# A change to a kernel

A Trainium2 kernel in raw Bass. Each change is traced through the code before it is run; then its result is given, and at the end why.

## The inputs

From the reference program:

~~~python
D_MODEL = 1024
BATCH = 1
SEQ = 512
DEPTH = 1
NSA_HEADS = 8
NSA_KV_GROUPS = 2
NSA_HEAD_DIM = 64
CMP_BLOCK = 32
CMP_STRIDE = 16
CMP_HIDDEN = 128
SEL_BLOCK = 64
SEL_TOPK = 8
WINDOW = 512
Q_BLOCK = 128
GLA_HEADS = 4
GLA_DK = 64
GLA_DV = 128
GLA_CHUNK = 64
GLA_LOWRANK = 16
GLA_TAU = 16.0
D_FF = 2816
EPS = 1e-6
NEG_INF = -1e30
FORCE = 1e9
NSA_Q_W = NSA_HEADS * NSA_HEAD_DIM
NSA_KV_W = NSA_KV_GROUPS * NSA_HEAD_DIM
GLA_K_W = GLA_HEADS * GLA_DK
GLA_V_W = GLA_HEADS * GLA_DV
D_MIX = NSA_Q_W + GLA_V_W
IN_SPLITS = (NSA_Q_W, NSA_KV_W, NSA_KV_W, NSA_KV_W, NSA_KV_W, NSA_KV_W, NSA_KV_W, NSA_HEADS * 3, GLA_K_W, GLA_K_W, GLA_V_W, GLA_V_W, GLA_LOWRANK)
D_IN_PROJ = sum(IN_SPLITS)
D_POOL = D_MODEL
POOL_GROUPS = 4
POOL_GROUP_DIM = D_POOL // POOL_GROUPS
POOL_WINDOWS = (2, 4, 8, 16)
D_MLSTM = D_MODEL
MLSTM_HEADS = 4
HEAD_DIM = D_MLSTM // MLSTM_HEADS
N_DIRS = 2
CONV_WIDTH = 5
CHUNK = 128
N_BRANCHES = 2
NEG_INIT = -1e30
_drawn_inputs = setup_inputs
def setup_inputs(seed=0):
    out = dict(first_inputs(seed))
    for name, value in second_inputs(seed + 1).items():
        if name != "x":
            out[name + "_2"] = value
    return out
def setup_inputs(seed=0):
    import zlib
    import numpy as np
    out = dict(_drawn_inputs(seed))
    spreads = {}
    factors = {'ffn1_norm': 3.915,
     'nsa_pe_k': 64.0,
     'nsa_pe_v': 32.961,
     'gla_norm': 21.793,
     'ffn2_norm': 5.996,
     'conv_qk_b_2': 8.0,
     'b_igate_2': 51.494,
     'nsa_w1_k': 5.354,
     'nsa_w2_k': 5.082}
    for name, (base, spread) in spreads.items():
        noise = np.random.default_rng([zlib.crc32(name.encode()), seed]).standard_normal(out[name].shape)
        drawn = base * np.exp(spread * noise) if base else spread * noise
        out[name] = __import__('jax').numpy.asarray(drawn.astype(out[name].dtype))
    for name, factor in factors.items():
        out[name] = (out[name] * factor).astype(out[name].dtype)
    return out
~~~

## The kernel

This version passes the check below. Parts that the changes do not touch are left out, as marked.

~~~python
from contextlib import ExitStack
import concourse.bass as bass
import numpy as np
from concourse import mybir
F32 = mybir.dt.float32
F32R = mybir.dt.float32r
I32 = mybir.dt.int32
ALU = mybir.AluOpType
ACT = mybir.ActivationFunctionType
AX = mybir.AxisListType
P = 128
T = 512
D = 1024
DC = D // P
TT = T // P
FF = 2816
FT = FF // P
EPS = 1e-6
NEG = -1e30
NH, NG, DH = 8, 2, 64
# ... lines 21 to 26 stand in the diff
NCH = T // MC
VW = MD + 1
Y_FREE = 2
# ... lines 30 to 34 left out
def kept(t):
    return t if t < MT_Q else t - HPG
RING = 3
POOL_ADDS = 6
PV_BANK = 4
# ... lines 40 to 58 left out
U_PA = U_MIX2 + 2
U_OUT = U_PA + 2 * DC
NUNITS = U_OUT + DC
# ... lines 62 to 68 stand in the diff
CONST_COLS = _at
FIRST_CONST = CONSTS["dist"][0]
PARAMS = {}
_at = 0
for _name, _width in (("g_ffn1", DC), ("g_mix", DC), ("g_ffn2", DC), ("g_final", DC), ("g_pre", DC),
                      ("g_post", DC), ("b_a", 2), ("g_gla", 1), ("pool_scale", DC), ("conv_w", 16 * CONV),
                      ("conv_b", 16), ("g_mlstm", DC), ("b_merge", 2 * DC), ("b_if", 1), ("pe", 32),
                      ("w2", 2 * DH), ("w_a2", GH * GDK)):
# ... lines 77 to 79 left out
class Chain:
    def __init__(self, engine, sem):
        self.engine, self.sem, self.n, self.offset = engine, sem, 0, 0
# ... lines 83 to 86 left out
    def enter(self, i, per):
        self.offset, self.per, self.first = i * per, per, self.n
    def leave(self, count):
        assert self.n - self.first == self.per, (self.n - self.first, self.per)
        self.n, self.offset = self.first + count * self.per, 0
def build(nc, dram, out):
    with ExitStack() as ctx:
        def sb(name, shape, dt=F32, scope=ctx):
            return scope.enter_context(nc.sbuf_tensor(name, shape, dt))
        def sem(name):
            return ctx.enter_context(nc.semaphore(name))
        ps = ctx.enter_context(nc.psum_tensor("ps", [P, 8, T], F32))
# ... lines 99 to 104 left out
        scr = sb("scr", [P, DC, T])
# ... lines 106 to 113 left out
        def c_(name):
            at, width = CONSTS[name]
            return const[:, at:at + width]
        def p_(name, a=0, b=None):
            at, width = PARAMS[name]
            return param[:, at + a:at + (width if b is None else b)]
        ident, ones = c_("ident"), c_("ones")
        g_both, g_square = both_col[:, 0:DC], both_col[:, DC:2 * DC]
        def weight(name, c):
            return g_both[:, c:c + 1] if name == "both" else p_(name, c, c + 1)
# ... lines 124 to 129 left out
        mixer = ExitStack()
        own = ExitStack()
        queries = sb("queries", [P, HPG, T], F32, own)
# ... lines 133 to 145 stand in the diff
        prob_t = sb("prob_t", [P, 4, T], F32, mixer)
        bias = sb("bias", [P, NG, T], F32, mixer)
        beyond = sb("beyond", [P, 2, T], F32, mixer)
# ... lines 149 to 157 stand in the diff
        psum_l = sb("psum_l", [P, 2 * RING], F32, mixer)
        decay = sb("decay", [P, 2, T], F32, mixer)
        gv_tok = sb("gv_tok", [P, TT, GH * GDV], F32, mixer)
        intra = sb("intra", [P, 2, 2, P], F32, mixer)
        state = sb("state", [P, 2, 2, GDV], F32, mixer)
        mixer.close()
# ... lines 164 to 194 left out
        m_lo = sb("m_lo", [P, DC, T], F32R, second)
        g_row = sb("g_row", [P, D], F32, second)
        second.close()
# ... lines 198 to 204 stand in the diff
            return proj[:, kept(t), :]
        kst_tok = proj[:, 0:2, :].rearrange("p a t -> p (a t)").rearrange("p (q d) -> p q d", q=TT)
        k_in, q_in = proj[:, kept(MT_GK):kept(MT_GK) + 2, :], proj[:, kept(MT_GQ):kept(MT_GQ) + 2, :]
        o_tok = proj[:, kept(MT_GV):kept(MT_GV) + GH, :]
        square_junk = scr[:, 2 * RING, :]
# ... lines 210 to 212 left out
        yb = scr[:, 0:2, :]
        a_tok, wk_tok, floor_tok = (scr[:, 6 + k // 2, k % 2 * 256:k % 2 * 256 + 256].rearrange("p (c r) -> p c r", c=NCH)
# ... lines 215 to 219 left out
        w1_in = sem("w1_in")
# ... lines 221 to 224 left out
        cmp_pe = sem("cmp_pe")
        gel_done = sem("gel_done")
        kvc_done = sem("kvc_done")
        cexp_ready, cexp_done, cprob_done = sem("cexp_ready"), sem("cexp_done"), sem("cprob_done")
        pct_done = [sem("pct_done_even"), sem("pct_done_odd")]
# ... lines 230 to 234 left out
        z_ready, gln_done, b_done, eb_done = sem("z_ready"), sem("gln_done"), sem("b_done"), sem("eb_done")
# ... lines 236 to 246 left out
        unit_done = sem("unit_done")
# ... lines 248 to 269 left out
        PAIRS = [(j, b, qt) for j in range(HPG) for b in range(2) for qt in range(TT)]
# ... lines 271 to 333 left out
        def _(sp):
# ... lines 335 to 352 left out
            for n, (tt, half) in enumerate(PIECES):
# ... lines 354 to 357 left out
                sp.dma_start(out[tt * P:(tt + 1) * P, half * T:(half + 1) * T], scr[:, n, :]).then_inc(out_sem, 16)
            sp.wait_ge(out_sem, 16 * len(PIECES))
        @block.gpsimd
        def _(pool):
# ... lines 362 to 376 left out
            for tt in range(TT):
                own = o_tok[:, tt, :].rearrange("p (h d) -> p h d", h=GH)
# ... lines 379 to 390 left out
        def _(pe):
# ... lines 392 to 422 left out
            def spread_columns(bank, columns):
                for q in range(TT):
                    mm = nc.tensor.matmul(ps[:, bank, q * P:(q + 1) * P], columns[:, q:q + 1].to_broadcast([P, P]),
                                          ident, start=True, stop=True)
# ... lines 427 to 493 left out
            def project():
                for u in range(MTILES):
# ... lines 496 to 500 left out
                    elif u == 2:
                        row_of_roots(1)
                    elif u == 3:
                        decay_arguments()
                    elif u == 4:
                        turn_gates()
                    elif u == 6:
                        compress(0)
                    elif u == 7:
                        compress(1)
                    elif u == 10:
                        compressed_heads()
                    elif u == 11:
                        turn_state_keys()
                    elif u == 12:
                        compressed_scores()
# ... lines 517 to 529 stand in the diff
                        turn_linear_values(1)
            def decay_arguments():
                pe.wait_ge(proj_done, 2 + MT_GATE + 1)
                r = slice(32, 32 + LOWR)
                for m in range(2):
                    nc.tensor.matmul(ps[:, 6 + m, :], p_("w_a2", m * P, (m + 1) * P)[r], tile_(MT_GATE)[r],
                                     start=True, stop=True).then_inc(z_ready, 1)
            def turn_gates():
                for tt in range(TT):
                    at = slice(tt * P, (tt + 1) * P)
                    mm = nc.tensor.transpose(ps[:, 4, tt * 3 * NH:(tt + 1) * 3 * NH], tile_(MT_GATE)[0:3 * NH, at],
                                             ident[0:3 * NH, 0:3 * NH])
                mm.then_inc(tok_ready, 1)
            def compress(s):
                pe.wait_ge(w1_in, 32)
                pe.wait_ge(rows_done, s + 1)
                for lp in range(CMP_BLOCK // 2):
                    mm = nc.tensor.matmul(ps[:, s, 0:NG * NCMP], w1[:, s, lp, :],
                                          rows[:, s, lp, :, :].rearrange("p g n -> p (g n)"),
                                          start=(lp == 0), stop=(lp == CMP_BLOCK // 2 - 1))
# ... lines 550 to 564 stand in the diff
                    pe.wait_ge(kst_done, m + 1)
                    for tt in range(TT):
                        at = slice(tt * P, (tt + 1) * P)
                        mm = nc.tensor.transpose(ps[:, m, at], gtmp[:, 4 * m, at], ident)
                    mm.then_inc(kst_turned, 1)
            def compressed_scores():
                pe.wait_ge(proj_done, 2 + MT_Q + HPG)
                pe.wait_ge(gln_done, 2)
                pe.wait_ge(kvc_done, 1)
                for qt in range(TT):
                    for h in range(NH):
# ... lines 576 to 582 stand in the diff
                for b, t in enumerate((MT_VS, MT_VW)):
                    pe.wait_ge(proj_done, 2 + t + 1)
                    for tt in range(TT):
# ... lines 586 to 599 stand in the diff
                for tt in range(TT):
                    at = slice(tt * P, (tt + 1) * P)
                    mm = nc.tensor.transpose(ps[:, GV_BANKS[h], at], tile_(MT_GV + h)[:, at], ident)
                mm.then_inc(gv_turned, 1)
            def scores(m):
                j, b, qt = PAIRS[m]
                w = (qt + 1) * P
                for g in range(NG):
                    r = slice(g * DH, (g + 1) * DH)
                    if m >= 1:
                        pe.wait_ge(neg_done, 2 * m - 1 + g)
                    nc.tensor.matmul(ps[:, g, 0:w], queries[r, j, qt * P:(qt + 1) * P],
                                     tile_((MT_KS, MT_KW)[b])[r, 0:w], start=True, stop=True
                                     ).then_inc(score_ready, 1)
            def attention():
                def turn(m):
                    j, b, qt = PAIRS[m]
                    for g in range(NG):
# ... lines 618 to 620 left out
                        for kt in range(qt + 1):
                            at = slice(kt * P, (kt + 1) * P)
                            mm = nc.tensor.transpose(ps[:, 2 + g, at], prob[:, 2 * (m % RING) + g, at], ident)
                        mm.then_inc(turn_ready, 1)
                def values(m):
                    j, b, qt = PAIRS[m]
# ... lines 627 to 629 left out
                    for kt in range(qt + 1):
                        for g in range(NG):
                            mm = nc.tensor.matmul(ps[g * DH:(g + 1) * DH, PV_BANK, qt * P:(qt + 1) * P],
                                                  v_tok[:, kt, b, g * DH:(g + 1) * DH],
                                                  prob_t[:, 2 * (m % 2) + g, kt * P:(kt + 1) * P],
# ... lines 635 to 643 stand in the diff
                    if tt:
                        pe.wait_ge(o_copied, tt)
                    for h, m, half in HEADS_OF:
                        r = slice(half * GDK, (half + 1) * GDK)
# ... lines 648 to 650 left out
                def state_addition(n):
                    if n:
                        pe.wait_ge(state_done, n)
                    tt, ck = n // 2, slice(n % 2 * GC, (n % 2 + 1) * GC)
                    for h, m, half in HEADS_OF:
                        r = slice(half * GDK, (half + 1) * GDK)
                        at = n % 2 * 2 * GDV + m * GDV
                        mm = nc.tensor.matmul(ps[r, ADD_BANK, at:at + GDV],
                                              kst_tok[ck, tt, m * P + half * GDK:m * P + (half + 1) * GDK],
                                              gv_tok[ck, tt, h * GDV:(h + 1) * GDV], start=True, stop=True,
                                              skip_group_check=True)
                    mm.then_inc(add_ready, 1)
                def linear_intra(tt):
                    pe.wait_ge(a_done, tt + 1)
                    for h, m, half in HEADS_OF:
                        at = O_AT + m * P
                        mm = nc.tensor.matmul(ps[:, HALF_BANK + half, at:at + P], intra[:, half, m, :],
                                              gv_tok[:, tt, h * GDV:(h + 1) * GDV], start=(m == 0), stop=False, skip_group_check=True)
                    mm.then_inc(i_used, 1)
                def linear_inter(n):
                    if n:
                        pe.wait_ge(state_done, n)
                        for h, m, half in HEADS_OF:
                            r = slice(half * GDK, (half + 1) * GDK)
                            ck, at = slice(n % 2 * GC, (n % 2 + 1) * GC), O_AT + m * P
                            mm = nc.tensor.matmul(ps[ck, HALF_BANK + half, at:at + P], q_in[r, m, n * GC:(n + 1) * GC],
                                                  state[r, m, n % 2, :], start=False, stop=False,
                                                  skip_group_check=True)
                        mm.then_inc(a_used, 1)
                def linear_turn(tt):
# ... lines 681 to 683 left out
                    for h, m, half in HEADS_OF:
                        at = (2 * half + m) * GDV
                        mm = nc.tensor.transpose(ps[:, GO_BANKS[tt], h * P:(h + 1) * P], o_tok[:, tt, at:at + GDV], ident)
                    mm.then_inc(go_turned, 1)
                def linear(m):
                    tt, step = m // LIN_SLOTS, m % LIN_SLOTS
                    if tt < TT:
                        if step == 0 and tt:
                            state_addition(2 * tt)
                        elif step == 1:
# ... lines 694 to 697 left out
                        elif step == 2:
                            linear_intra(tt)
                            linear_inter(2 * tt)
                        elif step == 3:
# ... lines 702 to 704 left out
                    elif 26 <= m < 26 + TT:
                        linear_turn(m - 26)
                for m in range(NPAIR):
# ... lines 708 to 714 stand in the diff
                    turn(m)
                    if m >= 1:
                        values(m - 1)
                values(NPAIR - 1)
            class Joined:
                def __init__(self, first, second):
                    self.first, self.second = first, second
                def __getitem__(self, at):
                    return (self.first if at[1] < HPG else self.second)[at]
            def to_stream(u0, n, hi, lo, ready):
                def two(i, chunks=None):
                    for j in range(2):
                        pe.wait_ge(x_done, DC * n + 2 * i + j - 1)
                        tile_unit(unit(u0 + j, 2, i), 2 + j, hi, lo, chunks if j == 0 else None, first=HPG)
# ... lines 729 to 734 left out
            def head_values(half):
                for n in range(V_UNITS):
                    u, _, slot = unit(U_VALUES[half] + n)
                    pe.wait_ge(w_lo_done, u + 1)
                    for kk in range(2):
                        k, at = 2 * n + kk, slice(kk * T, (kk + 1) * T)
                        if half == 0:
                            pe.wait_ge(raw_lo_done, DC * 3 + k + 1)
                        for tt in range(TT):
# ... lines 744 to 748 left out
                            tok, acc = slice(tt * P, (tt + 1) * P), ps[:, tt, :]
# ... lines 750 to 755 left out
            def turn_rows():
                pe.wait_ge(row_args, 1)
                pe.wait_ge(row_exp, 1)
                for n, (src, bank) in enumerate(((rows_of[3][0:64], 5), (rows_of[2][0:64], 6), (raw_f, 4))):
                    for c in range(NCH):
                        mm = nc.tensor.transpose(ps[:, bank, c * 64:(c + 1) * 64], src[:, c * MC:(c + 1) * MC],
                                                 ident[0:64, 0:64])
# ... lines 763 to 936 left out
        def _(act):
            def head(un):
# ... lines 939 to 941 left out
                nc.scalar.activation(w_hi[:, slot, :], w_raw[:, slot, :], ACT.Copy).then_inc(w_hi_done, 1)
# ... lines 943 to 946 left out
            def squares(n, lo, hi):
                for c in range(lo, hi):
# ... lines 949 to 952 left out
                    nc.scalar.activation(scr[:, c, :], x[:, c, :], ACT.Square).then_inc(sq_done, 1)
            def raw_head(n, c, gain):
# ... lines 955 to 958 left out
                nc.scalar.activation(h_hi[:, c, :], x[:, c, :], ACT.Copy, scale=weight(gain, c)).then_inc(raw_hi_done, 1)
            def root(n):
                act.wait_ge(ssq_done, n + 1)
                nc.scalar.activation(r_col[:, :], ps[:, 0, 0:TT], ACT.Sqrt, scale=1.0 / D, bias=c_("eps")).then_inc(rms_done, 1)
            def root_row(n):
                act.wait_ge(spread_done, n + 1)
                nc.scalar.activation(r_row[:, :], ps[:, 6 if n == 3 else 1, :], ACT.Copy).then_inc(r_row_done, 1)
            def root_of_both():
                act.wait_ge(ssq_done, 4)
                nc.scalar.activation(x_col[:, :], ps[:, 5, 0:TT], ACT.Sqrt, scale=1.0 / D, bias=c_("eps")).then_inc(rms_done, 1)
                act.wait_ge(mean_done, 1)
                nc.scalar.activation(r_col[:, :], g_col[:, 0:TT], ACT.Sqrt, scale=1.0 / D, bias=c_("eps")).then_inc(rms_done, 1)
            def stream_head(c):
                act.wait_ge(hn_done, c + 1)
                nc.scalar.activation(n_hi[:, c, :], ps[:, STREAM_BANKS[c % 2], :], ACT.Copy).then_inc(hn_hi_done, 1)
            def ffn(u0, n, norm_of, gain):
                def pair(i, first=False):
                    for f in range(2):
# ... lines 977 to 988 left out
                        nc.scalar.activation(hid_hi[:, bass.ds(2 * i + f, 1), :].rearrange("p a t -> p (a t)"),
                                             hid[:, f, :], ACT.Copy).then_inc(hid_hi_done, 1)
# ... lines 991 to 1013 left out
            def project():
                act.wait_ge(unit_done, U_PROJ)
                act.dma_start(w1[:, :, :, :].rearrange("p s l n -> p (s l n)"), dram["w1"]).then_inc(w1_in, 16)
                act.dma_start(cbias[:, :], dram["cbias"]).then_inc(w1_in, 16)
                def take(u):
                    head(unit(U_PROJ + u + 2))
                    if u == 1:
                        root(1)
                    elif u == 2:
                        root_row(1)
                    elif MT_GR < u <= MT_GR + GH:
                        linear_gate(u - 1)
# ... lines 1026 to 1028 left out
                for u in range(MTILES):
                    take(u)
                    if u == 3:
                        duplicate()
                    elif u == 4:
                        decay_arguments()
                    elif u == 5:
                        logarithms()
                    elif u in (6, 7):
                        decays(u - 6)
                    elif u == 8:
                        act.wait_ge(tok_ready, 1)
                        nc.scalar.activation(gate_tok[:, :, :].rearrange("p q c -> p (q c)"), ps[:, 4, 0:TT * 3 * NH],
                                             ACT.Sigmoid).then_inc(gate_done, 1)
# ... lines 1043 to 1058 stand in the diff
                    elif u == 21:
                        linear_values(0)
                        exponent(1)
                        linear_values(1)
            def linear_values(h):
                act.wait_ge(gv_turned, h + 1)
                nc.scalar.activation(gv_tok[:, :, h * GDV:(h + 1) * GDV],
                                     ps[:, GV_BANKS[h], :].rearrange("p (q d) -> p q d", q=TT), ACT.Copy
                                     ).then_inc(gv_copied, 1)
            def duplicate():
                act.wait_ge(proj_done, 2 + 2)
                for s in range(2):
                    for g in range(NG):
                        for half in range(2):
                            act.dma_start(dup[half * DH:(half + 1) * DH, 2 * s + g, :],
                                          tile_(MT_KC + s)[g * DH:(g + 1) * DH]).then_inc(dup_in, 16)
            def decay_arguments():
                for m in range(2):
                    act.wait_ge(z_ready, m + 1)
                    nc.scalar.activation(gtmp[:, 4 * m, :], ps[:, 6 + m, :], ACT.Identity, bias=p_("b_a", m, m + 1))
                    link(nc.scalar.activation(gtmp[:, 4 * m + 1, :], ps[:, 6 + m, :], ACT.Abs, bias=p_("b_a", m, m + 1)))
            def logarithms():
                for m in range(2):
                    link(nc.scalar.activation(gtmp[:, 4 * m + 2, :], gtmp[:, 4 * m + 1, :], ACT.Exp, scale=-1.0))
                for m in range(2):
                    nc.scalar.activation(gtmp[:, 4 * m + 1, :], gtmp[:, 4 * m + 2, :], ACT.Ln, bias=c_("one")
# ... lines 1085 to 1093 left out
            def exponent(m):
                w = (PAIRS[m][2] + 1) * P
                for g in range(NG):
# ... lines 1097 to 1100 left out
            def attention():
                def copy(m):
# ... lines 1103 to 1105 left out
                    for g in range(NG):
                        act.wait_ge(turn_ready, 2 * m + g + 1)
                        nc.scalar.activation(prob_t[:, 2 * (m % 2) + g, 0:w], ps[:, 2 + g, 0:w], ACT.Copy
                                             ).then_inc(prob_t_done, 1)
                def head_of(j):
                    act.wait_ge(oc_done, j + 1)
                    nc.scalar.activation(o_hi[:, j, :], ps[:, PV_BANK, :], ACT.Copy).then_inc(o_hi_done, 1)
# ... lines 1113 to 1122 left out
                def linear_head(h):
                    act.wait_ge(go_done, TT)
                    nc.scalar.activation(h_hi[:, 4 + h, :], gated_v[:, h, :], ACT.Copy).then_inc(go_hi, 1)
# ... lines 1126 to 1183 left out
            def scale_x(c):
                nc.scalar.activation(x[:, c, :], x[:, c, :], ACT.Copy, scale=p_("g_final", c, c + 1)).then_inc(xg_done, 1)
            def gate_logarithms():
# ... lines 1187 to 1191 left out
                nc.scalar.activation(rows_of[1], rows_of[2], ACT.Ln, bias=c_("one")).then_inc(row_l, 1)
            def row_exponentials():
# ... lines 1194 to 1200 left out
                nc.scalar.activation(row_i[0:64, :], raw_i, ACT.Copy).then_inc(row_exp, 1)
            def mlstm(h, units=True, core=True):
                p = h - 1
                def take(j, dst, func):
                    act.wait_ge(unit_done, U_HEADS + HEAD_UNITS * h + j + 1)
                    if dst is None:
                        dst = merged[:, bass.ds(2 * h + j - 4, 1), :].rearrange("p a t -> p (a t)")
                    nc.scalar.activation(dst, ps[:, head_bank(j, core), :], func).then_inc(ev_done, 1)
# ... lines 1209 to 1241 left out
                def y_head():
                    for e in range(2):
                        act.wait_ge(y_done, Y_FREE + 2 * p + e + 1)
                        nc.scalar.activation(y_hi[:, bass.ds(2 * p + e, 1), :].rearrange("p a t -> p (a t)"),
                                             yb[:, e, :], ACT.Copy).then_inc(y_hi_done, 1)
                before = {1: [lambda: decays(0), lambda: decays(1)], 6: [squared, root], HEAD_UNITS: [y_head]}
                for j in range(HEAD_UNITS + 1):
# ... lines 1249 to 1257 left out
                    for i in () if units else GATE_B_AT_ACT[j]:
# ... lines 1259 to 1262 left out
                        nc.scalar.activation(merged[:, i, :], ps[:, i % 2, :], ACT.Sigmoid,
                                             bias=p_("b_merge", DC + i, DC + i + 1)).then_inc(ev_done, 1)
# ... lines 1265 to 1268 left out
            def merge_a():
                with act.Fori(0, DC // 2) as i:
                    for j in range(2):
# ... lines 1272 to 1274 left out
                        nc.scalar.activation(gate[:, j, :], ps[:, 4 + 2 * j, :], ACT.Sigmoid,
                                             bias=p_("b_merge")[:, bass.ds(2 * i + j, 1)]).then_inc(mg_sig, 1)
# ... lines 1277 to 1279 left out
                        nc.scalar.activation(m_hi[:, at, :], merged[:, at, :], ACT.Copy).then_inc(m_hi_done, 1)
            def pooled():
                act.wait_ge(mg_done, DC + 2)
                act.dma_start(inv_count[:, :, :].rearrange("p w t -> p (w t)"), dram["inv_count"]).then_inc(inv_in, 16)
                def pool_head(c):
                    act.wait_ge(pool_done, c + 1)
                    nc.scalar.activation(y_hi[:, c, :], scr[:, c, :], ACT.Copy).then_inc(y_hi_done, 1)
                for j in range(DC):
# ... lines 1288 to 1293 left out
                    nc.scalar.activation(u_pad[:, j % 2, 8:8 + T], ps[:, 2 + j % 2, :], ACT.Copy).then_inc(ev_done, 1)
# ... lines 1295 to 1308 left out
                for n in range(2):
                    head(unit(U_MIX2 + n + 2))
                    for c in range(4 * n, 4 * n + 4):
                        act.wait_ge(y_done, Y_FREE + 2 * MH + c + 1)
                        nc.scalar.activation(y_hi[:, c, :], scr[:, c, :], ACT.Copy).then_inc(y_hi_done, 1)
# ... lines 1314 to 1329 left out
            def first_head(u):
                act.wait_ge(raw_full[u], 16)
                nc.scalar.activation(w_hi[:, u, :], w_raw[:, u, :], ACT.Copy).then_inc(w_hi_done, 1)
# ... lines 1333 to 1359 left out
        def _(dve):
# ... lines 1361 to 1424 left out
            def take(first, end):
                for u in range(first, end):
                    dve.wait_ge(unit_done, U_PROJ + u + 1)
                    if MT_GQ <= u < MT_Q + HPG:
                        dst = queries[:, u - MT_Q, :] if u >= MT_Q else tile_(u)
                        ins = nc.vector.scalar_tensor_tensor(dst, ps[:, project_bank(u), :], DH ** -0.5, r_row[:, :],
                                                             ALU.mult, ALU.mult)
                    else:
                        ins = nc.vector.tensor_tensor(tile_(u), ps[:, project_bank(u), :], r_row[:, :], ALU.mult)
# ... lines 1434 to 1439 stand in the diff
                take(0, 5)
                dve.wait_ge(dup_in, 8 * 16)
                for s in range(2):
                    for half in range(2):
                        r = slice(half * DH, (half + 1) * DH)
                        for part in range(2):
                            tok = dup[r, 2 * s:2 * s + 2, :].rearrange("p g (n c) -> p c g n", c=16)
                            src = tok[:, half:16:2, :, part:part + NCMP]
                            pos = p_("pe", s * 16 + part * 8, s * 16 + part * 8 + 8)[r].unsqueeze(2).unsqueeze(3)
                            ins = nc.vector.tensor_tensor(rows[r, s, part * 8:part * 8 + 8, :, :], src,
                                                          pos.to_broadcast([DH, 8, NG, NCMP]), ALU.add)
                    ins.then_inc(rows_done, 1)
                take(5, 7)
                for m in range(2):
# ... lines 1454 to 1456 left out
                    nc.vector.tensor_tensor_scan(s[3], c_("keep"), s[2], 0.0, ALU.mult, ALU.add).then_inc(b_done, 1)
                take(7, 8)
                for m in range(2):
# ... lines 1460 to 1462 left out
                    last = b3[:, :, GC - 1:GC].to_broadcast([P, T // GC, GC])
                    nc.vector.tensor_tensor(s[2].rearrange("p (n c) -> p n c", c=GC), last, b3, ALU.subtract
                                            ).then_inc(kst_diff, 1)
                take(8, 10)
                for m in range(2):
# ... lines 1468 to 1471 left out
                    dve.wait_ge(eb_done, 2 * m + 2)
                    nc.vector.tensor_tensor(k_in[:, m, :], k_in[:, m, :], s[1], ALU.mult)
# ... lines 1474 to 1481 stand in the diff
                    dve.wait_ge(kst_turned, m + 1)
                    nc.vector.tensor_copy(kst_tok[:, :, m * P:(m + 1) * P],
                                          ps[:, m, :].rearrange("p (q d) -> p q d", q=TT)).then_inc(kst_copied, 1)
                take(12, 13)
                dve.wait_ge(cmp_pe, 4)
                dve.wait_ge(w1_in, 32)
# ... lines 1488 to 1499 stand in the diff
                for b in range(2):
                    dve.wait_ge(tok_ready, 2 + b)
                    nc.vector.tensor_copy(v_tok[:, :, b, :], ps[:, 4 + b, :].rearrange("p (q d) -> p q d", q=TT)
                                          ).then_inc(tok_done, 1)
                take(14, 15)
                dve.wait_ge(gate_done, 1)
                dve.wait_ge(cexp_done, 1)
                chain.link(nc.vector.tensor_reduce(c_sum[:, :], sc3, AX.X, ALU.add))
# ... lines 1508 to 1522 stand in the diff
            def biases(j):
                if j:
                    dve.wait_ge(neg_done, 2 * PER_J * j)
                for g in range(NG):
                    h = j + HPG * g
                    ins = nc.vector.tensor_scalar(bias[:, g, :], c_("dist"), c_("slope")[:, h:h + 1], None, ALU.mult)
                ins.then_inc(bias_done, 1)
                dve.wait_ge(bias_done, j + 1)
            def negative(m):
                j, b, qt = PAIRS[m]
                w = (qt + 1) * P
                for g in range(NG):
# ... lines 1535 to 1541 left out
            def attention():
                def finish(m):
                    j, b, qt = PAIRS[m]
                    w, r = (qt + 1) * P, 2 * (m % RING)
# ... lines 1546 to 1548 left out
                    for g in range(NG):
                        h = j + HPG * g
                        nc.vector.tensor_scalar(prob[:, r + g, 0:w], prob[:, r + g, 0:w], psum_l[:, r + g:r + g + 1],
                                                gate_tok[:, qt, 3 * h + b + 1:3 * h + b + 2], ALU.mult, ALU.mult
                                                ).then_inc(prob_done, 1)
                def tail_of(j):
                    dve.wait_ge(o_hi_done, j + 1)
                    nc.vector.tensor_tensor(o_lo[:, j, :], ps[:, PV_BANK, :], o_hi[:, j, :].bitcast(F32),
                                            ALU.subtract).then_inc(o_lo_done, 1)
                def linear_mask(tt):
# ... lines 1559 to 1561 left out
                    nc.vector.copy_predicated(intra[:, :, :, :],
                                              c_("gmask").bitcast(I32).unsqueeze(1).unsqueeze(1).to_broadcast([P, 2, 2, P]),
                                              ps[:, HALF_BANK:HALF_BANK + 2, 0:O_AT].rearrange("p e (m t) -> p e m t", m=2)).then_inc(a_done, 1)
                def linear_state(n):
# ... lines 1566 to 1570 left out
                    for m in range(2):
# ... lines 1572 to 1575 left out
                        else:
                            end = n * GC + GC - 1
# ... lines 1578 to 1584 left out
                def linear_out(tt):
                    dve.wait_ge(go_turned, tt + 1)
                    dve.wait_ge(gr_done, GH)
                    own = gated_v[:, :, tt * P:(tt + 1) * P]
# ... lines 1589 to 1708 left out
            def mlstm(h, units=True, core=True):
# ... lines 1710 to 1725 left out
                def gate_product(e):
                    dve.wait_ge(ev_done, HEAD_UNITS * h + 6 + e + 3)
                    og = merged[:, bass.ds(2 * h + e, 1), :].rearrange("p a t -> p (a t)")
                    nc.vector.tensor_tensor(og, og, scr[:, 4 + e, :], ALU.mult).then_inc(og_done, 1)
# ... lines 1730 to 1856 left out
            def pooled():
# ... lines 1858 to 1860 left out
                def tail(c, first):
                    dve.wait_ge(y_hi_done, first + c + 1)
                    nc.vector.tensor_tensor(y_lo[:, c, :], scr[:, c, :], y_hi[:, c, :].bitcast(F32), ALU.subtract
                                            ).then_inc(y_lo_done, 1)
                for c in range(DC):
# ... lines 1866 to 1877 left out
                    nc.vector.tensor_tensor(scr[:, c, :], scr[:, c, :], u[:, 8:8 + T], ALU.subtract).then_inc(pool_done, 1)
# ... lines 1879 to 1889 left out
            def output():
                dve.wait_ge(g_row_in, 16)
                dve.wait_ge(xt_done, DC)
                for n, (tt, half) in enumerate(PIECES):
# ... lines 1894 to 1896 left out
                    nc.vector.scalar_tensor_tensor(scr[:, n, :], ps[:, n, :], r_col[:, tt:tt + 1], g_row[:, half * T:(half + 1) * T],
# ... lines 1898 to 1920 left out
            chain.link(nc.vector.tensor_tensor(g_square, p_("g_final"), p_("g_final"), ALU.mult))
            nc.vector.tensor_tensor(g_both, p_("g_final"), p_("g_pre"), ALU.mult).then_inc(both_done, 1)
# ... lines 1923 to 1935 left out
def constants():
    c = np.zeros((P, CONST_COLS), np.float32)
    def put(name, value):
        at, width = CONSTS[name]
        c[:, at:at + width] = value
    p = np.arange(P)
    put("ident", np.eye(P))
# ... lines 1943 to 1945 left out
    dist = p[:, None] - (np.arange(T)[None, :] - (T - P))
    put("dist", np.where(dist >= 0, dist, 256 * -NEG))
    put("keep", (np.arange(T) % GC != 0)[None, :])
# ... lines 1949 to 1962 stand in the diff
    inv = np.stack([1.0 / (np.clip(tok + (w - 1 - w // 2), 0, T - 1) - np.clip(tok - w // 2, 0, T - 1) + 1)
                    for w in POOL_W]).astype(np.float32)
# ... lines 1965 to 1967 left out
    return c, cbias, inv, row_const
# ... lines 1969 to 1977 left out
def layout(i):
    i = {k: np.asarray(v) for k, v in i.items()}
    split = np.cumsum([NH * DH] + [NG * DH] * 6 + [NH * 3, GH * GDK, GH * GDK, GH * GDV, GH * GDV, LOWR])
    q, kc, vc, ks, vs, kw, vw, gn, gq, gk, gv, gr, ga = np.split(i["w_in"][0], split[:-1], axis=1)
    q = q.reshape(D, NG, HPG, DH).transpose(0, 2, 1, 3).reshape(D, NH * DH)
# ... lines 1983 to 1985 left out
    w_out = np.concatenate([w_out[:NH * DH].reshape(NG, HPG, DH, D).transpose(1, 0, 2, 3).reshape(NH * DH, D),
                            w_out[NH * DH:]], axis=0)
    w2 = i["w_in_2"][0]
    sizes = [D] * 7 + [16, D, D]
    u_a, z_a, q2, k2, v2, o2, z_b, gates, g_a, g_b = np.split(w2, np.cumsum(sizes)[:-1], axis=1)
# ... lines 1991 to 2012 left out
    def put(name, value, rows=slice(None)):
        at, width = PARAMS[name]
# ... lines 2015 to 2035 left out
    w1 = np.stack([i["nsa_w1_k"][0], i["nsa_w1_v"][0]]).reshape(2, CMP_BLOCK // 2, P, CMP_HID)
    w1 = w1.transpose(2, 0, 1, 3).reshape(P, -1)
    const, cbias, inv, row_const = constants()
# ... lines 2039 to 2052 left out
~~~

## The check

Each version is built for the chip and then run in the instruction-level simulator with its race detector on. The run must end, and the outputs must be finite and agree with the reference within bounds. A version can fail by a data race, a semaphore race, a deadlock, NaN or inf, wrong values, a read of memory that it has not written, or a refusal by the build. The simulator fills memory that was never written with NaN and refuses most reads of bytes that still belong to an earlier tile. The race detector takes semaphore waits and drains, with what follows from them, as order. Queue order serves between TensorE's matmuls and transposes, except in the row-tile case below; on another engine it does not order a compute instruction's write after an earlier compute instruction's read, whatever the distance. It also counts as data races, when nothing orders them, two engines on one PSUM bank and 32-partition quadrant, reads included; two matmuls from different row tiles of one tiling mode into one bank and quadrant; and two Pool instructions in which different Q7 cores both read or both write the same 16 partitions, the cores being counted from each operand's start partition. A wait on an engine's compute instruction covers its earlier compute instructions. Most reads of SBUF or PSUM bytes last written under another tensor's name are refused, padding included.

## Change 1, to the kernel above

~~~diff
--- before.py
+++ after.py
@@ -21,6 +21,7 @@
 HPG = NH // NG
 CMP_BLOCK, CMP_STRIDE, CMP_HID = 32, 16, 128
 NCMP = (T - CMP_BLOCK) // CMP_STRIDE + 1
+NC32 = NCMP + 1
 GH, GDK, GDV, GC = 4, 64, 128, 64
 LOWR = 16
 MH, MD, MC = 4, 256, 128
@@ -62,7 +63,7 @@
 CONSTS = {}
 _at = 0
 for _name, _width in (("ident", P), ("ones", P), ("eps", 1), ("one", 1), ("dist", T), ("keep", T),
-                      ("gmask", P), ("cvalid", TT * NCMP), ("slope", NH), ("upper", P), ("lower", P),
+                      ("gmask", P), ("cvalid", TT * NC32), ("slope", NH), ("upper", P), ("lower", P),
                       ):
     CONSTS[_name] = (_at, _width)
     _at += _width
@@ -133,13 +134,14 @@
         own.close()
         o_hi = sb("o_hi", [P, HPG, T], F32R, mixer)
         own = ExitStack()
-        cbias = sb("cbias", [P, TT * NH * NCMP], F32, own)
+        cbias = sb("cbias", [P, TT * NH * NC32], F32, own)
         own.close()
         o_lo = sb("o_lo", [P, HPG, T], F32R, mixer)
         own = ExitStack()
         w1 = sb("w1", [P, 2, CMP_BLOCK // 2, CMP_HID], F32, own)
         own.close()
-        pc_t = sb("pc_t", [NCMP, NH, T], F32, mixer)
+        pc_t = sb("pc_t", [P, NH, T], F32, mixer)
+        gel_four, pc_t = pc_t[:, NG, 0:NG * HPG * NC32].rearrange("p (g n) -> p g n", g=NG), pc_t[:, 0:NG, :]
         own = ExitStack()
         gtmp = sb("gtmp", [P, 8, T], F32, own)
         own.close()
@@ -149,9 +151,9 @@
         proj = sb("proj", [P, MTILES - HPG, T], F32, mixer)
         v_tok = sb("v_tok", [P, TT, 2, NG * DH], F32, mixer)
         gate_tok = sb("gate_tok", [P, TT, 3 * NH], F32, mixer)
-        gel = sb("gel", [P, 2, NG * NCMP], F32, mixer)
-        kc_t = sb("kc_t", [P, NCMP], F32, mixer)
-        vc_tok = sb("vc_tok", [NCMP, NG, DH], F32, mixer)
+        gel = sb("gel", [P, 2, NG * NC32], F32, mixer)
+        kc_t = sb("kc_t", [P, NC32], F32, mixer)
+        vc_tok = sb("vc_tok", [P, NG, DH], F32, mixer)
         c_max = sb("c_max", [P, TT * NH], F32, mixer)
         c_sum = sb("c_sum", [P, TT * NH], F32, mixer)
         nmax = sb("nmax", [P, 2 * RING], F32, mixer)
@@ -198,7 +200,7 @@
         dup = scr[:, 0:4, :]
         rows = scr[:, 4:8, :].rearrange("p a t -> p (a t)")[:, 0:2 * 16 * NG * NCMP].rearrange(
             "p (s l g n) -> p s l g n", s=2, l=16, g=NG)
-        c_score = scr[:, 0:2, :].rearrange("p a t -> p (a t)")[:, 0:TT * NH * NCMP].rearrange(
+        c_score = scr[:, 0:2, :].rearrange("p a t -> p (a t)").rearrange(
             "p (q h n) -> p q h n", q=TT, h=NH)
         prob = scr[:, 0:2 * RING, :]
         def tile_(t):
@@ -517,13 +519,11 @@
                     elif u == 13:
                         turn_values()
                     elif u == 17:
-                        turn_compressed(0)
-                    elif u == 19:
-                        turn_compressed(4)
+                        turn_compressed()
                     elif u == 20:
                         pe.wait_ge(kst_copied, 2)
                         scores(0)
-                        pe.wait_ge(pct_done[1], NH // 2)
+                        pe.wait_ge(pct_done[1], 1)
                         turn_linear_values(0)
                     elif u == 21:
                         scores(1)
@@ -550,15 +550,13 @@
                 mm.then_inc(cmp_pe, 1)
             def compressed_heads():
                 pe.wait_ge(gate_done, 1)
-                pe.wait_ge(gel_done, 2)
+                pe.wait_ge(gel_done, 2 + NG)
                 for g in range(NG):
                     at = slice(g * NCMP, (g + 1) * NCMP)
                     nc.tensor.matmul(ps[g * DH:(g + 1) * DH, 4, 0:NCMP], p_("w2", 0, DH), gel[:, 0, at],
                                      start=True, stop=True)
                 for g in range(NG):
-                    at = slice(g * NCMP, (g + 1) * NCMP)
-                    mm = nc.tensor.matmul(ps[0:NCMP, 5, g * DH:(g + 1) * DH], gel[:, 1, at], p_("w2", DH, 2 * DH),
-                                          start=True, stop=True)
+                    mm = nc.tensor.matmul(ps[:, 5, g * DH:(g + 1) * DH], gel_four[:, g, :], p_("w2", DH, 2 * DH), start=True, stop=True)
                 mm.then_inc(cmp_pe, 1)
             def turn_state_keys():
                 for m in range(2):
@@ -576,7 +574,7 @@
                         g, j = h // HPG, h % HPG
                         r = slice(g * DH, (g + 1) * DH)
                         at = (qt * HPG + j) * 32
-                        mm = nc.tensor.matmul(ps[:, 6 + g, at:at + NCMP], queries[r, j, qt * P:(qt + 1) * P],
+                        mm = nc.tensor.matmul(ps[:, 6 + g, at:at + NC32], queries[r, j, qt * P:(qt + 1) * P],
                                               kc_t[r, :], start=True, stop=True)
                 mm.then_inc(cmp_pe, 1)
             def turn_values():
@@ -586,14 +584,13 @@
                         at = slice(tt * P, (tt + 1) * P)
                         mm = nc.tensor.transpose(ps[:, 4 + b, at], tile_(t)[:, at], ident)
                     mm.then_inc(tok_ready, 1)
-            def turn_compressed(first):
+            def turn_compressed():
                 pe.wait_ge(cprob_done, 1)
                 pe.wait_ge(tok_done, 2)
-                for h in range(first, first + 4):
-                    if h >= 4:
-                        pe.wait_ge(pct_done[h % 2], h // 2 - 1)
+                for g in range(NG):
                     for qt in range(TT):
-                        mm = nc.tensor.transpose(ps[0:NCMP, 4 + h % 4, qt * P:(qt + 1) * P], c_score[:, qt, h, :], ident)
+                        four = c_score[:, qt, g * HPG:(g + 1) * HPG, :].rearrange("p h n -> p (h n)")
+                        mm = nc.tensor.transpose(ps[:, 4 + g, qt * P:(qt + 1) * P], four, ident)
                     mm.then_inc(cmp_pe, 1)
             def turn_linear_values(h):
                 pe.wait_ge(proj_done, 2 + MT_GV + h + 1)
@@ -635,9 +632,10 @@
                                                   start=(m % PER_J == 0), stop=False, skip_group_check=True)
                     mm.then_inc(pv_done, 1)
                     if m % PER_J == PER_J - 1:
+                        r = slice(j * NC32, (j + 1) * NC32)
                         for g in range(NG):
-                            mm = nc.tensor.matmul(ps[g * DH:(g + 1) * DH, PV_BANK, :], vc_tok[:, g, :],
-                                                  pc_t[:, g * HPG + j, :], start=False, stop=True, skip_group_check=True)
+                            mm = nc.tensor.matmul(ps[g * DH:(g + 1) * DH, PV_BANK, :], vc_tok[r, g, :],
+                                                  pc_t[r, g, :], start=False, stop=True, skip_group_check=True)
                         mm.then_inc(oc_done, 1)
                 def linear_scores(tt):
                     tok = slice(tt * P, (tt + 1) * P)
@@ -708,7 +706,7 @@
                     if m + 2 < NPAIR:
                         scores(m + 2)
                     if m == 0:
-                        pe.wait_ge(pct_done[0], NH // 2)
+                        pe.wait_ge(pct_done[0], 1)
                         turn_linear_values(2)
                         turn_linear_values(3)
                     linear(m)
@@ -1043,16 +1041,20 @@
                     elif u == 9:
                         for s in range(2):
                             act.wait_ge(cmp_pe, s + 1)
-                            nc.scalar.activation(gel[:, s, :], ps[:, s, 0:NG * NCMP],
+                            nc.scalar.activation(gel[:, s, 0:NG * NCMP], ps[:, s, 0:NG * NCMP],
                                                  ACT.Gelu_apprx_tanh).then_inc(gel_done, 1)
+                        act.wait_ge(gel_done, 2)
+                        for g in range(NG):
+                            own = gel[:, 1, g * NCMP:g * NCMP + NC32].unsqueeze(1).to_broadcast([P, HPG, NC32])
+                            nc.scalar.activation(gel_four[:, g, :].rearrange("p (j n) -> p j n", j=HPG), own, ACT.Copy
+                                                 ).then_inc(gel_done, 1)
                     elif u == 14:
                         act.wait_ge(cexp_ready, 1)
                         flat = c_score.rearrange("p q h n -> p (q h n)")
                         nc.scalar.activation(flat, flat, ACT.Exp).then_inc(cexp_done, 1)
-                    elif u in (17, 19):
-                        for h in (1, 3) if u == 17 else (5, 7):
-                            act.wait_ge(cmp_pe, 5 + h)
-                            nc.scalar.activation(pc_t[:, h, :], ps[0:NCMP, 4 + h % 4, :], ACT.Copy).then_inc(pct_done[1], 1)
+                    elif u == 18:
+                        act.wait_ge(cmp_pe, 6)
+                        nc.scalar.activation(pc_t[:, 1, :], ps[:, 5, :], ACT.Copy).then_inc(pct_done[1], 1)
                     elif u == 20:
                         load_exponential()
                         exponent(0)
@@ -1434,6 +1436,8 @@
                     ins.then_inc(proj_done, 1)
             def beside_projections():
                 nc.vector.memset(intra[:, :, :, :], 0.0)
+                nc.vector.memset(gel[:, :, NG * NCMP:], 0.0)
+                nc.vector.memset(kc_t[:, NCMP:], 0.0)
                 inverse(1)
                 dve.wait_ge(r_row_done, 2)
                 dve.wait_ge(rest_in, 16)
@@ -1474,8 +1478,8 @@
                     nc.vector.tensor_tensor(q_in[:, m, :], q_in[:, m, :], decay[:, m, :], ALU.mult)
                 take(10, 11)
                 dve.wait_ge(cmp_pe, 3)
-                nc.vector.tensor_copy(kc_t[:, :], ps[:, 4, 0:NCMP])
-                nc.vector.tensor_copy(vc_tok[:, :, :].rearrange("p g d -> p (g d)"), ps[0:NCMP, 5, 0:NG * DH]
+                nc.vector.tensor_copy(kc_t[:, 0:NCMP], ps[:, 4, 0:NCMP])
+                nc.vector.tensor_copy(vc_tok[:, :, :].rearrange("p g d -> p (g d)"), ps[:, 5, 0:NG * DH]
                                       ).then_inc(kvc_done, 1)
                 take(11, 12)
                 for m in range(2):
@@ -1488,12 +1492,12 @@
                 cb = cbias[:, :].rearrange("p (q h n) -> p q h n", q=TT, h=NH)
                 for g in range(NG):
                     hs = slice(g * HPG, (g + 1) * HPG)
-                    psc = ps[:, 6 + g, :].rearrange("p (q h n) -> p q h n", q=TT, h=HPG)[:, :, :, 0:NCMP]
+                    psc = ps[:, 6 + g, :].rearrange("p (q h n) -> p q h n", q=TT, h=HPG)
                     ins = nc.vector.tensor_tensor(c_score[:, :, hs, :], psc, cb[:, :, hs, :], ALU.add)
                 chain.link(ins)
                 sc3 = c_score.rearrange("p q h n -> p (q h) n")
                 def rep_(v):
-                    return v.unsqueeze(2).to_broadcast([P, TT * NH, NCMP])
+                    return v.unsqueeze(2).to_broadcast([P, TT * NH, NC32])
                 chain.link(nc.vector.tensor_reduce(c_max[:, :], sc3, AX.X, ALU.max))
                 nc.vector.tensor_tensor(sc3, sc3, rep_(c_max[:, :]), ALU.subtract).then_inc(cexp_ready, 1)
                 take(13, 14)
@@ -1508,15 +1512,13 @@
                 chain.link(nc.vector.reciprocal(c_max[:, :], c_sum[:, :]))
                 g0 = gate_tok[:, :, :].rearrange("p q (h b) -> p (q h) b", b=3)[:, :, 0]
                 chain.link(nc.vector.tensor_tensor(c_sum[:, :], c_max[:, :], g0, ALU.mult))
-                valid = c_("cvalid").rearrange("p (q n) -> p q n", q=TT).unsqueeze(2).to_broadcast([P, TT, NH, NCMP])
+                valid = c_("cvalid").rearrange("p (q n) -> p q n", q=TT).unsqueeze(2).to_broadcast([P, TT, NH, NC32])
                 chain.link(nc.vector.tensor_tensor(c_score, c_score, valid, ALU.mult))
                 nc.vector.tensor_tensor(sc3, sc3, rep_(c_sum[:, :]), ALU.mult).then_inc(cprob_done, 1)
-                take(15, 17)
-                for h in range(0, NH, 2):
-                    if h % 4 == 0:
-                        take(17 + h // 2, 19 + h // 2)
-                    dve.wait_ge(cmp_pe, 5 + h)
-                    nc.vector.tensor_copy(pc_t[:, h, :], ps[0:NCMP, 4 + h % 4, :]).then_inc(pct_done[0], 1)
+                take(15, 19)
+                dve.wait_ge(cmp_pe, 5)
+                nc.vector.tensor_copy(pc_t[:, 0, :], ps[:, 4, :]).then_inc(pct_done[0], 1)
+                take(19, 21)
                 biases(0)
                 negative(0)
                 take(21, 22)
@@ -1949,14 +1951,14 @@
     k, q = p[:, None], p[None, :]
     put("gmask", (k <= q) & (k // GC == q // GC))
     t = np.arange(T).reshape(TT, P).T
-    end = np.arange(NCMP) * CMP_STRIDE + CMP_BLOCK - 1
-    valid = end[None, None, :] <= t[:, :, None]
+    end = np.arange(NC32) * CMP_STRIDE + CMP_BLOCK - 1
+    valid = (end[None, None, :] <= t[:, :, None]) & (np.arange(NC32) < NCMP)
     put("cvalid", valid.reshape(P, -1))
     slopes = np.exp2(-8.0 * np.arange(1, NH + 1) / NH)
     put("slope", -slopes[None, :])
     put("upper", np.where(k <= q, 0.0, NEG))
     put("lower", np.where(k >= q, 0.0, NEG))
-    center = np.arange(NCMP) * CMP_STRIDE + (CMP_BLOCK - 1) / 2.0
+    center = np.arange(NC32) * CMP_STRIDE + (CMP_BLOCK - 1) / 2.0
     cbias = -slopes[None, None, :, None] * (t[:, :, None, None] - center[None, None, None, :])
     cbias = np.where(valid[:, :, None, :], cbias, NEG).astype(np.float32).reshape(P, -1)
     tok = np.arange(T)
~~~

### Trace

Step 1. The hunks in order.
- NC32 = 32 is added beside NCMP = (512-32)//16+1 = 31.
- "cvalid" grows from 124 to 128 columns.
- cbias goes from 992 to 1024 columns. pc_t becomes [P, 8, 512], then is cut into gel_four (index 2, columns 0:256, as [P, 2, 128]) and pc_t[:, 0:2].
- gel goes to 64 columns per s, kc_t to 32, vc_tok to 128 partitions.
- c_score covers all 1024 columns of scr[:, 0:2].
- PE project: one turn_compressed at u 17, and pct_done[1] waited at 1.
- compressed_heads: gel_done >= 4, bank 5 on all partitions.
- compressed_scores writes 32 columns per block. turn_compressed does two groups, banks 4 and 5.
- The compressed value matmul uses rows 32j..32j+31. pct_done[0] is waited at 1.
- ACT: gel_four copies at u 9, pc_t copy at u 18.
- DVE: two memsets, kc_t and vc_tok copies, full-width score work, one pc_t copy.
- Host: tables padded to 32.

Step 2. Does gel_four hit live bytes? w1 is [P, 2, 16, 128], 16384 bytes, and pc_t is [P, 8, 512], also 16384 bytes at the address that `own.close()` frees. gel_four lies at bytes 4096..5119 of w1. ACT writes it after `act.wait_ge(cmp_pe, s + 1)` with s = 1, so both compress calls have finished, and they are w1's only printed readers. The later pc_t copies touch indices 0 and 1, not 2. The bytes are free.

Step 3. Is every gel column that the copies read written? For g = 0 the slice is 0:32, for g = 1 it is 31:63. Columns 0..61 come from Gelu and column 62 from `memset(gel[:, :, NG * NCMP:], 0.0)`. ACT reads its own Gelu output after `act.wait_ge(gel_done, 2)`. The memset precedes rows_done on DVE, PE waits rows_done before compress, and ACT waits cmp_pe, so the memset is ordered. Each copy fills 4 × 32 = 128 columns, so gel_four is whole and under the name pc_t. Legal: ACT reads a broadcast from SBUF and writes SBUF.

Step 4. Do the memsets land on bytes still used by the first FFN? gel and kc_t share addresses with earlier scopes, whose lines are left out. DVE takes the FFN sums from PSUM, which needs PE's last hidden reads to have completed, and DVE's own earlier reads feed PE through semaphores. The printed `memset(intra...)` stands at the same point, though at other bytes. The layout is unseen, so a small doubt remains. Gelu writes columns 0:62 only and the kc_t copy writes 0:31 only, so neither overlaps a memset.

Step 5. Semaphore counts. gel_done: 2 from Gelu plus 2 from the copies = 4, and PE waits 2 + NG = 4. cmp_pe: compress 1, 2; heads 3; scores 4; turn g = 0 gives 5, g = 1 gives 6. DVE waits 5 and reads bank 4; ACT waits 6 and reads bank 5. pct_done[0] and pct_done[1] reach 1 each, and PE waits 1 each. No printed wait on the old count of 4 remains.

Step 6. Can the new order hang? PE at u 17 needs cprob_done, which DVE gives after take(14,15) and ACT's exponential at u 14. DVE then runs take(15,19), units 15..18, before waiting cmp_pe 5, which PE issues at u 17. ACT at u 18 first makes the head of unit 20, then waits cmp_pe 6. PE's units 18 and 19 use heads made at ACT u 16 and 17. PE at u 20 waits pct_done[1] >= 1, given at ACT u 18. No cycle appears.

Step 7. PSUM banks. compressed_heads now writes all four quadrants of bank 5. PE has waited gate_done and gel_done, which lead back to DVE past the FFN. turn_values writes banks 4 and 5 after kvc_done was waited in compressed_scores. turn_compressed writes them after tok_done 2. Banks 6 and 7 now hold scores until DVE's psc reads; cprob_done, waited by PE, follows those reads, so a later linear-value transpose there is safe. GV_BANKS is not printed. The old waits divide even banks (pct_done[0]) from odd (pct_done[1]); bank 4 is still covered by the first, bank 5 by the second.

Step 8. Score shapes. Blocks start at (qt*4+j)*32, the last at 480, width 32, so banks 6 and 7 are fully written. kc_t column 31 is zero by memset and ordered by kvc_done. Row groups 0..63 and 64..127 go to different banks. c_score splits 1024 into 4 × 8 × 32. Its new columns 992..1023 overlay dup, whose reads lead through rows_done and PE to DVE's `wait_ge(cmp_pe, 4)`.

Step 9. Values in the padded column. cbias there is NEG, since valid has n < 31 (and end = 527 exceeds 511 anyway). For a token with a valid block the exponential is 0. For t < 31 all 32 entries give exp(0) = 1 and the sum is 32 rather than 31, but cvalid zeroes the row. Column 31 of the probabilities is therefore exactly 0 in every row.

Step 10. Transposition and head mapping. `four` is 128 contiguous columns (h n), so partition j*32+n of pc_t[:, g] holds head g*4+j, block n. vc_tok partition j*32+n holds gel_four column j*32+n times w2, the same block n. For g = 0, n = 31 it holds the other group's first block, finite, against probability 0. For j = 2, rows 64..95 of both operands pair correctly. Queries use h = j + 4g too.

Step 11. Is the K = 32 matmul at row 32j legal and race-free? The Trainium skill's tensor engine page allows start partitions 0/32/64/96 for operands and outputs; j = 3 gives 96. Within one j, g = 0 and 1 share a row tile and write different quadrants. The preceding v_tok matmuls use all 128 rows, another tiling mode. Might j = 0 and j = 1 race as different row tiles in bank 4? Between them oc_done, o_hi and o_lo reads and PER_J pairs stand; the wait before the bank's restart is in left-out lines 627 to 629, but it must already guard the bank against DVE and ACT reads. Accumulation has start=False onto columns that all four qt groups wrote.

Step 12. Does negative(0) overwrite c_score in scr while PE transposes it? Lines 1535 to 1541 are left out; scores(0) stands at PE u 20, after the transposes at u 17, and matmuls complete in order, so anything that consumes score_ready is after them.

Step 13. Weighing. Counts, shapes, ordering and values all close on printed lines. The riskiest new access is the gel_four write over w1, closed by `act.wait_ge(cmp_pe, s + 1)`. Remaining doubt rests on the memsets' early placement over FFN bytes and on 32-row tiles at partitions 32 to 96. The forecast is a pass.

Verdict before the run: it passes the check (chance of passing: 86 in 100).

### Result

The version passed the check.

## Why change 1 passed

A near version failed with a data race:

~~~text
RaceCondition: Single-core race (core 0)
WRITE(gtmp) without proper synchronization with prior op WRITE(w1) that updates w1_in to 16, but this WRITE only waited on w1_in >= 0. The prior op is SDMA packets on HWDGE queue of Activation (qActDynamicHW) engines 0,1,2,3,4,5,6,7,8,9,10,11,12,13,14,15 (#3 on engine 0).
Prior Instruction I-5348 : ACT DMACopy wait:S[unit_done]>=66 out=[dt.float32@w1_set:[[4096, 128], [1, 4096]]] in=[dt.float32@in_w1_set:[[4096, 128], [1, 4096]]] queue=qActDynamicHW mode=Copy oob_is_err=True cce_op=AluOpType.bypass single_packet=False ant_dge_precooked=True  update:S[w1_in]+=16
[cut]
~~~

From that version to this one:

~~~diff
--- before.py
+++ after.py
@@ -141,5 +141,6 @@
         w1 = sb("w1", [P, 2, CMP_BLOCK // 2, CMP_HID], F32, own)
         own.close()
-        pc_t = sb("pc_t", [P, NG, T], F32, mixer)
+        pc_t = sb("pc_t", [P, NH, T], F32, mixer)
+        gel_four, pc_t = pc_t[:, NG, 0:NG * HPG * NC32].rearrange("p (g n) -> p g n", g=NG), pc_t[:, 0:NG, :]
         own = ExitStack()
         gtmp = sb("gtmp", [P, 8, T], F32, own)
@@ -152,5 +153,4 @@
         gate_tok = sb("gate_tok", [P, TT, 3 * NH], F32, mixer)
         gel = sb("gel", [P, 2, NG * NC32], F32, mixer)
-        gel_four = sb("gel_four", [P, NG, HPG * NC32], F32, mixer)
         kc_t = sb("kc_t", [P, NC32], F32, mixer)
         vc_tok = sb("vc_tok", [P, NG, DH], F32, mixer)
~~~

The change could most easily have broken at the address of `gtmp`. `w1` and `pc_t` start at one address, because `own.close()` frees `w1`, and `gtmp` follows `pc_t`. In the passing version `pc_t = sb("pc_t", [P, NH, T], F32, mixer)` takes 8 × 512 × 4 = 16384 bytes, exactly `w1`'s 2 × 16 × 128 × 4, so `gtmp` begins where `w1` ends.

The near version had `[P, NG, T]`, 4096 bytes. That put `gtmp` 4096 bytes into `w1`, over its last 12288 bytes, or `gtmp` indices 0 to 5. ACT's `decay_arguments` writes indices 0, 1, 4 and 5 after waiting only for `z_ready`, which PE raises at u 3; PE waits `w1_in` only in `compress`, from u 6. Nothing orders ACT's write after the DMA, as "only waited on w1_in >= 0" says. The message names WRITE(gtmp) and WRITE(w1) but no ACT compute id; `decay_arguments` is the likely one.

The deciding rule is from the message: a write to bytes that an earlier DMA writes needs proper synchronization with that DMA, such as a wait on the DMA's semaphore. The skill's DMA page likewise says data has landed only at the full count. `gel_four` does overlay `w1`, but ACT writes it after `cmp_pe` 2, and PE waited `w1_in` 32 before those matmuls.

The trace in hindsight. The forecast was right. Step 2 came nearest: it recounted both sizes as 16384 bytes, yet used that only for `gel_four` and never asked where the next allocation, `gtmp`, would start. Step 13 named `gel_four` over `w1` as the riskiest access; its closing wait holds, but the size of `pc_t` was the larger risk. Step 4 rested on unseen FFN lines, steps 7, 11 and 12 partly on left-out ones. The pass settles for the simulator the doubts over the memsets and the 32-row tiles; a chip run is not run.

To carry over. When a change resizes a tensor in a stack of closed scopes, recompute the start of every tensor allocated after it, and check whether those now overlap an earlier scope's tensor whose DMA or readers the new writer does not wait for.
